# Attention: PSUM banks and hand-off of the first pair's query and key transposes

A Trainium2 kernel in raw Bass, reviewed for correctness before it was run.

## The reference

~~~python
import jax, jax.numpy as jnp
from jax import lax
import numpy as np
D_MODEL = 1024
BATCH = 1
SEQ = 1024
DEPTH = 2
GRID_W = 64
CTX_LEN = 256
EPS = 1e-6
F_GROUPS = 4
F_GDIM = 64
F_WIDTH = F_GROUPS * F_GDIM
NA_HEADS = 8
HEAD_DIM = 64
NA_WIDTH = NA_HEADS * HEAD_DIM
NA_WIN_R = 8
NA_WIN_C = 16
ATTN_SCALE = HEAD_DIM ** -0.5
ROPE_BASE = 10000.0
ROPE_HALF = HEAD_DIM // 2
ROPE_PER_AXIS = HEAD_DIM // 4
CONV_WIDTH = 256
CONV_K = 3
N_BRANCH = 3
COL_F = 0
COL_Q = COL_F + F_WIDTH
COL_K = COL_Q + NA_WIDTH
COL_V = COL_K + NA_WIDTH
COL_CX = COL_V + NA_WIDTH
COL_CB = COL_CX + CONV_WIDTH
COL_CC = COL_CB + CONV_WIDTH
COL_G = COL_CC + CONV_WIDTH
IN_WIDTH = COL_G + N_BRANCH * D_MODEL
N_EXPERTS = 16
N_GROUPS = 4
EXPERTS_PER_GROUP = N_EXPERTS // N_GROUPS
TOPK_GROUPS = 1
TOP_K = 2
D_EXPERT = 512
MOE_BLOCK = 128
kernel_name = 'hybrid_fourier_na_conv_grouped_moe_dit'
def rmsnorm(x, g):
    xf = x.astype(jnp.float32)
    y = xf * lax.rsqrt(jnp.mean(xf * xf, axis=-1, keepdims=True) + EPS)
    return (y * g.astype(jnp.float32)).astype(x.dtype)
def modulate(h, shift, scale):
    return h * (1.0 + scale) + shift
def axial_rope_tables(L, dtype):
    t = jnp.arange(L)
    row = (t // GRID_W).astype(jnp.float32)
    col = (t % GRID_W).astype(jnp.float32)
    inv = jnp.power(ROPE_BASE, -jnp.arange(ROPE_PER_AXIS, dtype=jnp.float32) / ROPE_PER_AXIS)
    ang = jnp.concatenate([row[:, None] * inv, col[:, None] * inv], axis=-1)
    return jnp.cos(ang)[:, None, :].astype(dtype), jnp.sin(ang)[:, None, :].astype(dtype)
def apply_rope(x, cos, sin):
    x1, x2 = x[..., :ROPE_HALF], x[..., ROPE_HALF:]
    return jnp.concatenate([x1 * cos - x2 * sin, x2 * cos + x1 * sin], axis=-1)
def q_heads(pq, qn_g):
    bsz, L, _ = pq.shape
    return rmsnorm(pq.reshape(bsz, L, NA_HEADS, HEAD_DIM), qn_g)
def kv_heads(pkv, kn_g):
    bsz, L, _ = pkv.shape
    k = rmsnorm(pkv[..., :NA_WIDTH].reshape(bsz, L, NA_HEADS, HEAD_DIM), kn_g)
    v = pkv[..., NA_WIDTH:].reshape(bsz, L, NA_HEADS, HEAD_DIM)
    return k, v
def fourier_mix(u):
    bsz, L, _ = u.shape
    ug = u.reshape(bsz, L, F_GROUPS, F_GDIM).astype(jnp.float32)
    f = jnp.fft.fft2(ug, axes=(1, 3), norm='ortho').real
    return f.reshape(bsz, L, F_WIDTH).astype(u.dtype)
def short_conv(xc, bg, cg, conv_w):
    u = cg * xc
    up = jnp.pad(u, ((0, 0), (1, 1), (0, 0)))
    y = conv_w[0] * up[:, :-2] + conv_w[1] * up[:, 1:-1] + conv_w[2] * up[:, 2:]
    return bg * y
def context_attention(q, k, v):
    bsz, L = q.shape[:2]
    s = jnp.einsum('bqhd,bkhd->bhqk', q, k).astype(jnp.float32) * ATTN_SCALE
    p = jax.nn.softmax(s, axis=-1).astype(v.dtype)
    return jnp.einsum('bhqk,bkhd->bqhd', p, v).reshape(bsz, L, NA_WIDTH)
def neighbourhood_attention(q, k, v, k_ctx, v_ctx, rpb):
    bsz, L, H, Dh = q.shape
    rows = L // GRID_W
    wr = min(NA_WIN_R, rows)
    qg = q.reshape(bsz, rows, GRID_W, H, Dh)
    kg = k.reshape(bsz, rows, GRID_W, H, Dh)
    vg = v.reshape(bsz, rows, GRID_W, H, Dh)
    r = jnp.arange(rows)
    row_start = jnp.clip(r - wr // 2, 0, rows - wr)
    row_idx = row_start[:, None] + jnp.arange(wr)[None, :]
    kb = kg[:, row_idx]
    vb = vg[:, row_idx]
    col = jnp.arange(GRID_W)
    col_start = jnp.clip(col - NA_WIN_C // 2, 0, GRID_W - NA_WIN_C)
    col_mask = (col[None, :] >= col_start[:, None]) & (col[None, :] < col_start[:, None] + NA_WIN_C)
    dr = row_idx - r[:, None] + (NA_WIN_R - 1)
    dc = jnp.clip(col[None, :] - col[:, None] + (NA_WIN_C - 1), 0, 2 * NA_WIN_C - 2)
    bias = rpb[:, dr][:, :, :, dc].transpose(1, 3, 0, 2, 4)
    s_loc = jnp.einsum('brqhd,brkwhd->brqhkw', qg, kb).astype(jnp.float32) * ATTN_SCALE
    s_loc = s_loc + bias.astype(jnp.float32)
    s_loc = jnp.where(col_mask[:, None, None, :], s_loc, -jnp.inf)
    s_ctx = jnp.einsum('brqhd,bkhd->brqhk', qg, k_ctx).astype(jnp.float32) * ATTN_SCALE
    n_loc = wr * GRID_W
    s = jnp.concatenate([s_loc.reshape(bsz, rows, GRID_W, H, n_loc), s_ctx], axis=-1)
    p = jax.nn.softmax(s, axis=-1).astype(v.dtype)
    p_loc = p[..., :n_loc].reshape(bsz, rows, GRID_W, H, wr, GRID_W)
    p_ctx = p[..., n_loc:]
    out = (jnp.einsum('brqhkw,brkwhd->brqhd', p_loc, vb)
           + jnp.einsum('brqhk,bkhd->brqhd', p_ctx, v_ctx))
    return out.reshape(bsz, L, NA_WIDTH)
def merge_branches(P, attn, w_f, w_na, w_cv, conv_w, w_o):
    f = fourier_mix(P[..., COL_F:COL_Q])
    y_cv = short_conv(P[..., COL_CX:COL_CB], P[..., COL_CB:COL_CC], P[..., COL_CC:COL_G], conv_w)
    g = jax.nn.sigmoid(P[..., COL_G:])
    g_f = g[..., :D_MODEL]
    g_na = g[..., D_MODEL:2 * D_MODEL]
    g_cv = g[..., 2 * D_MODEL:]
    merged = g_f * (f @ w_f) + g_na * (attn @ w_na) + g_cv * (y_cv @ w_cv)
    return merged @ w_o
def route(h, router_w, router_b):
    n = h.shape[0]
    s = jax.nn.sigmoid((h @ router_w).astype(jnp.float32))
    sb = s + router_b.astype(jnp.float32)
    gscore = lax.top_k(sb.reshape(n, N_GROUPS, EXPERTS_PER_GROUP), 2)[0].sum(-1)
    _, gidx = lax.top_k(gscore, TOPK_GROUPS)
    gmask = jnp.any(gidx[..., None] == jnp.arange(N_GROUPS), axis=1)
    emask = jnp.repeat(gmask, EXPERTS_PER_GROUP, axis=-1)
    _, eidx = lax.top_k(jnp.where(emask, sb, -jnp.inf), TOP_K)
    w = jnp.take_along_axis(s, eidx, axis=-1)
    w = w / jnp.sum(w, axis=-1, keepdims=True)
    return eidx, w
def moe_ffn(h, router_w, router_b, w1, w3, w2):
    n, d = h.shape
    eidx, wts = route(h, router_w, router_b)
    a = n * TOP_K
    flat_e = eidx.reshape(a)
    flat_t = jnp.repeat(jnp.arange(n, dtype=jnp.int32), TOP_K)
    flat_w = wts.reshape(a)
    order = jnp.argsort(flat_e)
    e_s, t_s, w_s = flat_e[order], flat_t[order], flat_w[order]
    counts = jnp.bincount(flat_e, length=N_EXPERTS)
    starts = jnp.cumsum(counts) - counts
    padded = (counts + MOE_BLOCK - 1) // MOE_BLOCK * MOE_BLOCK
    pends = jnp.cumsum(padded)
    pstarts = pends - padded
    dest = pstarts[e_s] + (jnp.arange(a) - starts[e_s])
    n_blk = (a + N_EXPERTS * (MOE_BLOCK - 1) + MOE_BLOCK - 1) // MOE_BLOCK
    p_len = n_blk * MOE_BLOCK
    tok_buf = jnp.full((p_len,), n, dtype=jnp.int32).at[dest].set(t_s)
    w_buf = jnp.zeros((p_len,), h.dtype).at[dest].set(w_s.astype(h.dtype))
    blk_e = jnp.minimum(jnp.searchsorted(pends, jnp.arange(n_blk) * MOE_BLOCK, side='right'), N_EXPERTS - 1)
    h_pad = jnp.concatenate([h, jnp.zeros((1, d), h.dtype)], axis=0)
    xb = h_pad[tok_buf].reshape(n_blk, MOE_BLOCK, d)
    def expert_block(args):
        xblk, e = args
        return (jax.nn.silu(xblk @ w1[e]) * (xblk @ w3[e])) @ w2[e]
    yb = lax.map(expert_block, (xb, blk_e)).reshape(p_len, d)
    out = jnp.zeros((n + 1, d), h.dtype).at[tok_buf].add(yb * w_buf[:, None])
    return out[:n]
def setup_inputs(seed: int = 0) -> dict:
    key = jax.random.key(seed)
    ks = jax.random.split(key, 24)
    D = D_MODEL
    def nrm(k, shape, scale):
        return jax.random.normal(k, shape, jnp.float32) * scale
    return {
        'x': nrm(ks[0], (BATCH, SEQ, D), 1.0),
        'c': nrm(ks[1], (BATCH, D), 1.0),
        'ctx': nrm(ks[2], (BATCH, CTX_LEN, D), 1.0),
        'c_ctx': nrm(ks[3], (D,), 1.0),
        'ada_w': nrm(ks[4], (DEPTH, D, 6 * D), 0.5 * D ** -0.5),
        'ada_b': nrm(ks[5], (DEPTH, 6 * D), 0.02),
        'norm1_g': 1.0 + nrm(ks[6], (DEPTH, D), 0.05),
        'w_in': nrm(ks[7], (DEPTH, D, IN_WIDTH), D ** -0.5),
        'qn_g': 1.0 + nrm(ks[8], (DEPTH, HEAD_DIM), 0.05),
        'kn_g': 1.0 + nrm(ks[9], (DEPTH, HEAD_DIM), 0.05),
        'rpb': nrm(ks[10], (DEPTH, NA_HEADS, 2 * NA_WIN_R - 1, 2 * NA_WIN_C - 1), 0.2),
        'conv_w': nrm(ks[11], (DEPTH, CONV_K, CONV_WIDTH), CONV_K ** -0.5),
        'w_f': nrm(ks[12], (DEPTH, F_WIDTH, D), F_WIDTH ** -0.5),
        'w_na': nrm(ks[13], (DEPTH, NA_WIDTH, D), NA_WIDTH ** -0.5),
        'w_cv': nrm(ks[14], (DEPTH, CONV_WIDTH, D), CONV_WIDTH ** -0.5),
        'w_o': nrm(ks[15], (DEPTH, D, D), D ** -0.5),
        'norm2_g': 1.0 + nrm(ks[16], (DEPTH, D), 0.05),
        'router_w': nrm(ks[17], (D, N_EXPERTS), D ** -0.5),
        'router_b': nrm(ks[18], (N_EXPERTS,), 0.01),
        'w1': nrm(ks[19], (DEPTH, N_EXPERTS, D, D_EXPERT), D ** -0.5),
        'w3': nrm(ks[20], (DEPTH, N_EXPERTS, D, D_EXPERT), D ** -0.5),
        'w2': nrm(ks[21], (DEPTH, N_EXPERTS, D_EXPERT, D), D_EXPERT ** -0.5),
    }
def reference(x, c, ctx, c_ctx, ada_w, ada_b, norm1_g, w_in, qn_g, kn_g, rpb, conv_w, w_f, w_na, w_cv, w_o,
              norm2_g, router_w, router_b, w1, w3, w2):
    bsz, L, d = x.shape
    cos, sin = axial_rope_tables(L, x.dtype)
    sc = jax.nn.silu(c)
    scc = jax.nn.silu(c_ctx)
    for l in range(DEPTH):
        last = l == DEPTH - 1
        mod = (sc @ ada_w[l] + ada_b[l])[:, None, :]
        mod_c = scc @ ada_w[l] + ada_b[l]
        sh1, sc1, g1, sh2, sc2, g2 = jnp.split(mod, 6, axis=-1)
        csh1, csc1, cg1, csh2, csc2, cg2 = jnp.split(mod_c, 6, axis=-1)
        hc = modulate(rmsnorm(ctx, norm1_g[l]), csh1, csc1)
        if last:
            k_c, v_c = kv_heads(hc @ w_in[l][:, COL_K:COL_CX], kn_g[l])
        else:
            Pc = hc @ w_in[l]
            q_c = q_heads(Pc[..., COL_Q:COL_K], qn_g[l])
            k_c, v_c = kv_heads(Pc[..., COL_K:COL_CX], kn_g[l])
            attn_c = context_attention(q_c, k_c, v_c)
            ctx_new = ctx + cg1 * merge_branches(Pc, attn_c, w_f[l], w_na[l], w_cv[l], conv_w[l], w_o[l])
        h = modulate(rmsnorm(x, norm1_g[l]), sh1, sc1)
        P = h @ w_in[l]
        q = apply_rope(q_heads(P[..., COL_Q:COL_K], qn_g[l]), cos, sin)
        k, v = kv_heads(P[..., COL_K:COL_CX], kn_g[l])
        k = apply_rope(k, cos, sin)
        attn = neighbourhood_attention(q, k, v, k_c, v_c, rpb[l])
        x = x + g1 * merge_branches(P, attn, w_f[l], w_na[l], w_cv[l], conv_w[l], w_o[l])
        h2 = modulate(rmsnorm(x, norm2_g[l]), sh2, sc2).reshape(bsz * L, d)
        if last:
            y = moe_ffn(h2, router_w, router_b, w1[l], w3[l], w2[l])
            x = x + g2 * y.reshape(bsz, L, d)
        else:
            h2c = modulate(rmsnorm(ctx_new, norm2_g[l]), csh2, csc2).reshape(bsz * CTX_LEN, d)
            y = moe_ffn(jnp.concatenate([h2, h2c], axis=0), router_w, router_b, w1[l], w3[l], w2[l])
            x = x + g2 * y[:bsz * L].reshape(bsz, L, d)
            ctx = ctx_new + cg2 * y[bsz * L:].reshape(bsz, CTX_LEN, d)
    return x
_drawn_inputs = setup_inputs
def setup_inputs(seed=0):
    import zlib
    import numpy as np
    out = dict(_drawn_inputs(seed))
    spreads = {}
    factors = {'qn_g': 5.909, 'kn_g': 5.512, 'rpb': 6.499}
    for name, (base, spread) in spreads.items():
        noise = np.random.default_rng([zlib.crc32(name.encode()), seed]).standard_normal(out[name].shape)
        drawn = base * np.exp(spread * noise) if base else spread * noise
        out[name] = __import__('jax').numpy.asarray(drawn.astype(out[name].dtype))
    for name, factor in factors.items():
        out[name] = (out[name] * factor).astype(out[name].dtype)
    return out
~~~

## The kernel before

This version passed the check below.

Parts that the change does not touch are left out, as marked.

~~~python
import concourse.bass as bass
from concourse import mybir
from contextlib import ExitStack
import numpy as np
F32 = mybir.dt.float32
F32R = mybir.dt.float32r
I32 = mybir.dt.int32
ALU = mybir.AluOpType
ACT = mybir.ActivationFunctionType
AX = mybir.AxisListType
P = 128
D = 1024
DEPTH = 2
SEQ = 1024
CTX = 256
GRID_W = 64
ROWS = SEQ // GRID_W
EPS = 1e-6
KD = D // P
NTX = SEQ // P
NT = (SEQ + CTX) // P
TOK = SEQ + CTX
F_WIDTH = 256
HEADS = 8
HD = 64
NAW = HEADS * HD
PAIRS = HEADS // 2
WIN_R = 8
WIN_C = 16
RPB_R = 2 * WIN_R - 1
RPB_C = 2 * WIN_C - 1
BLOCK_R, BLOCK_C = 8, 16
KEY_R, KEY_C = 12, 32
LOCAL = KEY_R * KEY_C
KEY_C0 = (0, 8, 24, 32)
BIAS_OF = (0, 1, 1, 2)
CONV = 256
KS = (0, 256, 768, 1280, 1792, 2560)
EXP = 16
GROUPS = 4
DE = 512
NEG = -1e30
V_C = 0
V_ADAB = V_C + 2 * KD
V_N1 = V_ADAB + DEPTH * 48
V_CONV = V_N1 + DEPTH * KD
V_QG = V_CONV + DEPTH * 6
V_RB = V_QG + DEPTH * 4 * HD
V_N2 = V_RB + EXP
V_TOTAL = V_N2 + DEPTH * KD
C_ID = 0
C_DFT = C_ID + P
C_DCTX = C_DFT + 4 * P
C_SEL = C_DCTX + 4 * CTX
C_ALT = C_SEL + 2
C_TOTAL = C_ALT + 2
ARENA = 51904
A_X = 0
A_H = A_X + NT * D
A_ATT = A_H + NT * D
A_FT = A_ATT + 4 * TOK
A_YC = A_FT + 2 * TOK
A_R = A_YC + 2 * TOK
A_U = ARENA - NT * F_WIDTH
A_W13 = A_H
A_QK = A_R + 12288
BIAS_SLOT = 2 * LOCAL + CTX
class Count:
    def __init__(self, sem, base=0):
        self.sem, self.base, self.n = sem, base, 0
    def up(self, instruction, by=1):
        instruction.then_inc(self.sem, by)
        self.n += by
        return instruction
    def now(self):
        return self.base + self.n
def hybrid_backbone(nc, a, out):
    with ExitStack() as es:
        def sb(name, shape, dt=F32):
            return es.enter_context(nc.sbuf_tensor(name, shape, dt))
        wide = [es.enter_context(nc.psum_tensor(f"wide{i}", [P, 1024], F32)) for i in range(2)]
        banks = [w[:, 512 * i:512 * i + 512] for w in wide for i in range(2)]
        banks += [es.enter_context(nc.psum_tensor(f"bank{i}", [P, 512], F32))[:] for i in range(4, 8)]
# ... lines 84 to 93 left out
        state = dict(
            nc=nc, a=a, out=out, banks=banks, wide=wide, vec=vec, mod=mod, scale1=scale1, ident=ident, eps=eps_col,
            silu=silu, select=select, squares=squares,
            slot_info=nc.dram_tensor("slot_info", [SLOTS, 2], I32).ap(),
            h2_rows=nc.dram_tensor("h2_rows", [TOK + P, D], F32).ap(),
            acc=nc.dram_tensor("acc", [TOK + P, D], F32).ap(),
            q_rows=nc.dram_tensor("q_rows", [TOK, NAW], F32).ap(),
            k_rows=nc.dram_tensor("k_rows", [TOK, NAW], F32).ap(),
            x_rows=nc.dram_tensor("x_rows", [TOK, D], F32).ap(),
            v_rows=nc.dram_tensor("v_rows", [TOK, NAW], F32).ap(),
            mod_rows=nc.dram_tensor("mod_rows", [DEPTH, 2, 2 * D], F32).ap(),
            gain_rows=nc.dram_tensor("gain_rows", [2 * DEPTH, D], F32).ap(),
# ... lines 106 to 113 left out
        def sem(name):
# ... lines 115 to 117 left out
            return stage_semaphores.enter_context(
                nc.semaphore(f"{name}_{names['stage']}", num=sets[names["stage"] % 2][n]))
        def pool_dma_sem(name):
            names["pool"] += 1
            return es.enter_context(nc.semaphore(f"{name}_{names['stage']}", num=sets[1][-1] + names["pool"]))
# ... lines 123 to 155 left out
STAGE_SEMS = 66
CAP = TOK
SLOTS = EXP * CAP + P
PLAN_EXPERT = 0
PLAN_START = 48
PLAN_USED = 96
PLAN_BEFORE = 97
PLAN = 120
RT_TRI = 0
RT_THR = RT_TRI + P
RT_IOTA = RT_THR + NT
RT_DESC = RT_IOTA + EXP
RT_START = RT_DESC + EXP
RT_UPTO = RT_START + EXP
RT_ROW = RT_UPTO + EXP
RT_FOLD = RT_ROW + 1
RT_SLOT = RT_FOLD + EXP
RT_TOK = RT_SLOT + P
RT_TOTAL = RT_TOK + NT
RW = 32
def split_product(pe, out, left, right, first, last):
    pe.matmul(out, left[0], right[0], start=first, stop=False)
    pe.matmul(out, left[0], right[1], start=False, stop=False)
    return pe.matmul(out, left[1], right[0], start=False, stop=last)
def keep_turning(s, pe, bank, count):
    for _ in range(count):
        pe.matmul(bank[:, 0:P], s["ident"][:], s["ident"][:], start=True, stop=True)
def tiles_of(rows, k, t0, tn):
    return rows[:, t0 // P:(t0 + tn) // P, k, :]
def by_tile(bank):
    return bank.rearrange("p (t n) -> p t n", n=P)
def apart(eng, passed):
    eng.sem_inc(passed, 1)
class Modulations:
    CH = 12
# ... lines 191 to 239 left out
FIRST_CHUNKS = 4
CONV_CHUNKS = 2
GATE_CHUNKS = 2 * Modulations.CH - FIRST_CHUNKS - CONV_CHUNKS
def norm_row(s, v, w):
    return s["place"]((A_ATT + 3072, w_rows_at()[1][1])[w] + v * D, D)
def norm_columns(s, layer, v, w, h):
    src = (s["scale1"][:], s["mod"][:, layer, 0:KD, :], s["mod"][:, layer - 1, 5 * KD:6 * KD, :])[v]
    return [src[:, 4 * h + j, w:w + 1] for j in range(4)]
def w_rows_at():
    base = (6144, 14336, 6144, 8192), (12288, 18432, 10240, 22528)
    return [[A_ATT + at for at in part] for part in base]
def arrive_and_project(s, layer, last):
    nc, sem, place, part, vec, mod, banks = (s[k] for k in ("nc", "sem", "place", "part", "vec", "mod", "banks"))
    HI, LO, U = part(A_H, NT, KD, P), part(A_X, NT, KD, P), place(A_U, NT, F_WIDTH)
    X, XN = place(A_H, NT, D), place(A_X, NT, D)
    F, Q, K, V = range(4)
# ... lines 256 to 290 left out
    NF = sum(c == F for c, _ in first)
    place_of = {item: n for n, item in enumerate(work)}
    rows = [(v, 1, h) for v in (2, 0, 1) for h in range(2)]
    NR = len(rows)
# ... lines 295 to 303 left out
    UNITS = 2 * KD + KD // 2
# ... lines 305 to 356 left out
    with nc.Block() as block:
# ... lines 358 to 422 left out
        def _(pe):
# ... lines 424 to 490 left out
            def product(n):
                c, t = work[n]
                m = n - N1
                if m < 0:
                    bank = bank_of(n)
                    if n >= 4:
                        was = work[n - 4][0]
# ... lines 498 to 505 left out
                else:
                    bank = (4 + m) % 8
                    if m == 0:
                        pe.wait_ge(s_lo, 2 * NT)
# ... lines 510 to 518 left out
                for k in range(KD):
                    if t == 0 and m >= 0:
                        pe.wait_ge(s_whi, split_at[c] + k + 1)
                        pe.wait_ge(s_wlo, split_at[c] + k + 1)
                    mm = split_product(pe, banks[bank][:, 0:width[c]], (HI[:, t, k, :], LO[:, t, k, :]),
                                       (whi[c][:, k], wlo[c][:, k]), k == 0, k == KD - 1)
                mm.then_inc(s_mm, 1)
# ... lines 526 to 699 left out
        def _(dve):
# ... lines 701 to 751 left out
            def modulate_unit(u):
                dve.wait_ge(s_turn, u + 1)
                for j, (to, of) in enumerate(zip(columns_of(full[u % 2], u), columns_of(banks[5 + u % 2][:], u))):
                    dve.wait_ge(s_kept, chunk_of(u) + j + 1)
                    gain, shift = gain_and_shift(u, j)
                    dve.tensor_scalar(to, of, gain, shift, ALU.mult, ALU.add).then_inc(s_full, 1)
            def leave_unit(u):
                dve.wait_ge(s_full, passed(u))
# ... lines 760 to 811 left out
            RQ = V_QG + layer * 4 * HD
# ... lines 813 to 857 left out
        def _(pool):
            RQ = V_QG + layer * 4 * HD
# ... lines 860 to 887 left out
FOLD = NTX // 2
FOLD2 = FOLD // 2
SERIES = ((0, FOLD2, SEQ // 8), (FOLD2 * (SEQ // 8), FOLD2, SEQ // 8), (FOLD * (SEQ // 8), FOLD, SEQ // 4))
TABLE = FOLD * (SEQ // 8) + FOLD * (SEQ // 4)
# ... lines 892 to 895 left out
def folded_rows(s):
    rows = s["place"](A_U, NT, F_WIDTH)
    sums = s["place"](A_R + 3 * KD * P + TABLE + FOLD2 * F_WIDTH, FOLD, F_WIDTH)
    return s["place"](A_R + 3 * KD * P + TABLE, FOLD2, F_WIDTH), sums, rows[:, FOLD:NTX]
def half_spectrum(s, pe, bank, ct, table):
    twice, sums, odd = folded_rows(s)
    for (at, tiles, n), rows, c0 in zip(SERIES, (twice, sums[:, FOLD2:FOLD], odd), (0, SEQ // 8, SEQ // 4)):
        for t in range(tiles):
            mm = pe.matmul(bank[:, c0:c0 + n], rows[:, t, ct * P:(ct + 1) * P], table[:, at + t * n:at + (t + 1) * n],
                           start=t == 0, stop=t == tiles - 1)
    return mm
def conv_branch(s, layer, last):
    nc, sem, place, vec, banks = s["nc"], s["sem"], s["place"], s["vec"], s["banks"]
    part = s["part"]
    HI, LO, YC = part(A_H, NT, KD, P), part(A_X, NT, KD, P), place(A_YC, 2, TOK)
    W = 3 * P
# ... lines 912 to 915 left out
    U = place(A_U, NT, F_WIDTH)
    at = A_ATT + 4096 + 512
    UW = TOK + 4
# ... lines 919 to 924 left out
    if layer == 0:
        ada = Modulations(s, FIRST_CHUNKS, CONV_CHUNKS, [place(A_ATT, KD, 512)],
                          place(A_ATT + 4096, 512))
        ada_at = {5: 0, 12: 1}
    segs = [(0, SEQ, 0)] + ([] if last else [(SEQ, CTX, SEQ + 2)])
    s_ahead, s_sine, s_fold = sem("cosines_loaded"), sem("sines_loaded"), sem("rows_folded")
    s_whi, s_wlo, s_mm, s_zero = sem("weights_hi"), sem("weights_lo"), sem("conv_product"), sem("conv_zeros")
    s_x, s_g, s_u, s_y = sem("conv_x"), sem("conv_gate"), sem("conv_u"), sem("conv_y")
    NW = len(spans)
# ... lines 934 to 1051 left out
def fourier_branch(s, layer, last):
    nc, sem, place, banks = s["nc"], s["sem"], s["place"], s["banks"]
    U, FT = place(A_U, NT, F_WIDTH), place(A_FT, 2, TOK)
    H = SEQ // 2
    at = A_R
    at += 8192
    small = place(at, 4, P)
    dctx = place(at + 512, 2, 2, CTX)
    ab = place(at + 1536, 4, 512)
    s_qk = sem("attention_inputs_loaded")
    NL = 1 + NTX + (0 if last else 1) + 2
# ... lines 1063 to 1069 left out
    with nc.Block() as block:
        @block.sync
        def _(sp):
# ... lines 1073 to 1075 left out
            sp.dma_start(alt, consts[:, C_ALT:C_ALT + 2]).then_inc(s_small, 16)
            sp.dma_start(dctx, consts[:, C_DCTX:C_DCTX + 4 * CTX].rearrange("p (a b c) -> p a b c", b=2, c=CTX))\
                .then_inc(s_small, 16)
            load_queries_and_keys(s, sp, 0, last, s_qk, s_qk)
# ... lines 1080 to 1082 left out
        def _(pe):
            def over_tokens(bank, n, ct, tiles, rhs):
                for m, t in enumerate(tiles):
                    mm = pe.matmul(banks[bank][:, 0:n], U[:, t, ct * P:(ct + 1) * P], rhs(m), start=m == 0,
                                   stop=m == len(tiles) - 1)
                mm.then_inc(s_mm, 1)
# ... lines 1089 to 1103 left out
            if not last:
                for w in range(2):
                    for ct in range(2):
                        if w == 1 and ct == 1:
                            pe.wait_ge(s_f, 5)
                        over_tokens(2 * w + ct, CTX, ct, range(NTX, NT), lambda m: dctx[:, m, w, :])
                pe.wait_ge(s_ab, 12)
                pe.wait_ge(s_odd, 2)
                for ct in range(2):
                    for w in range(2):
                        mm = pe.matmul(banks[4 + ct][:, 0:CTX], small[:, 2 + w, :], ab[:, 2 * w + ct, 0:CTX],
                                       start=w == 0, stop=w == 1)
                    mm.then_inc(s_fm, 1)
        @block.scalar
        def _(act):
            for i in range(4):
# ... lines 1120 to 1123 left out
                in_order = ab[:, i, :].rearrange("p (m e) -> p e m", e=4)
                bank = banks[(6, 7, 2, 3)[i]][:, 0:H]
                act.activation(in_order[:, 0:4:2], bank[:, 0:H // 2].rearrange("p (e m) -> p e m", e=2), ACT.Copy)\
                    .then_inc(s_ab, 1)
                act.activation(ab[:, i, :].rearrange("p (m e) -> p e m", e=2)[:, 1], bank[:, H // 2:H], ACT.Copy)\
                    .then_inc(s_ab, 1)
            for ct in range(2):
# ... lines 1131 to 1134 left out
            if not last:
                for i in range(4):
                    act.wait_ge(s_mm, 5 + i)
                    act.activation(ab[:, i, 0:CTX], banks[i][:, 0:CTX], ACT.Copy).then_inc(s_ab, 1)
                act.wait_ge(s_ab, 12)
        @block.vector
        def _(dve):
# ... lines 1142 to 1149 left out
            if not last:
                for ct in range(2):
                    dve.wait_ge(s_fm, 4 + ct)
                    dve.tensor_copy(FT[:, ct, SEQ:TOK], banks[4 + ct][:, 0:CTX]).then_inc(s_f, 1)
            dve.wait_ge(s_f, 5 if last else 7)
def attention_inputs(s):
    place = s["place"]
    qs, ks = place(A_QK, NT, P), place(A_QK + TOK, NT, P)
    return qs, ks, [place(A_QK + 2 * TOK + i * BIAS_SLOT, BIAS_SLOT) for i in range(3)]
def load_queries_and_keys(s, sp, pair, last, q_loaded, k_loaded):
    qs, ks, _ = attention_inputs(s)
    cols = slice(pair * P, (pair + 1) * P)
    sp.dma_start(ks, s["k_rows"][:, cols].rearrange("(t p) d -> p t d", p=P)).then_inc(k_loaded, 16)
    for rb in range(2):
        rows = s["q_rows"][rb * 512:(rb + 1) * 512, cols].rearrange("(r b c) d -> b r c d", r=BLOCK_R, b=4)
        for cb in range(4):
            sp.dma_start(qs[:, 4 * rb + cb], rows[cb]).then_inc(q_loaded, 16)
    if not last:
        sp.dma_start(qs[:, NTX:NT], s["q_rows"][SEQ:TOK, cols].rearrange("(t p) d -> p t d", p=P)).then_inc(q_loaded, 16)
def load_bias_rows(s, sp, layer, pair, k, loaded):
    to = attention_inputs(s)[2][(pair * 6 + k) % 3]
    for h in range(2):
        c0 = h * (LOCAL + CTX)
        sp.dma_start(to[:, c0:c0 + LOCAL], s["a"]["bias"][layer, pair, k, :, h]).then_inc(loaded, 16)
def attention(s, layer, last):
    nc, sem, place, banks, wide, ident = s["nc"], s["sem"], s["place"], s["banks"], s["wide"], s["ident"]
    ATT = place(A_ATT, PAIRS, TOK)
    at = A_R
    VW = [place(at + b * 18 * P, 16, P) for b in range(2)]
    VC = [place(at + b * 18 * P + 16 * P, 2, P) for b in range(2)]
    at += 36 * P
    QT = [place(at + b * 2 * TOK, TOK) for b in range(2)]
    KT = [place(at + b * 2 * TOK + TOK, TOK) for b in range(2)]
    at += 4 * TOK
    KEYS = LOCAL + CTX
    pr = [[place(at + (2 * b + h) * KEYS, KEYS) for h in range(2)] for b in range(2)]
    at += 4 * KEYS
    qs, ks, bias = attention_inputs(s)
    at = A_QK + 2 * TOK + 3 * BIAS_SLOT
    PT = 11 * P
    pt = [place(at + b * PT, PT) for b in range(2)]
    at += 2 * PT
    st = [place(at + b * 8, 8) for b in range(4)]
    NB = 8
    PER = NB if last else NB + 2
    tiles = [(pair, j) for pair in range(PAIRS) for j in range(PER)]
    N = len(tiles)
    steps = []
    for pair in range(PAIRS):
        if pair == 0:
            steps += [("turn", 0, 0), ("turn", 0, 1)]
        for j in range(PER):
            steps.append(("tile", pair * PER + j, 0))
            if j in (4, 5) and pair + 1 < PAIRS:
                steps.append(("turn", pair + 1, j - 4))
    load_of = [0, 1, 1, 2, 3, 4, 4, 5]
    last_user = [0, 2, 3, 4, 6, 7]
    s_zero, s_q, s_k = sem("bias_zeros"), sem("q_loaded"), sem("k_loaded")
    s_v = [sem(f"v_loaded_{b}") for b in range(2)]
    s_bias = [sem(f"bias_loaded_{i}") for i in range(3)]
    s_kt, s_qc, s_kc = sem("qk_turned"), sem("q_copied"), sem("k_copied")
    s_sc, s_bi, s_nm = sem("scores"), sem("biased"), sem("neg_max")
    s_pr, s_ri = sem("probs"), sem("inverse_sums")
    s_t = [sem(f"probs_turned_{i}") for i in range(3)]
    s_c = [sem(f"turned_copied_{i}") for i in range(3)]
    s_pv, s_at, s_ahead = sem("weighted"), sem("normalised"), sem("gate_weights_loaded")
    NQD = NB + (0 if last else 1)
    def local(n):
        return tiles[n][1] < NB
    def groups_of(n, h):
        pair, j = tiles[n]
        ctx = [VC[pair % 2][:, m, h * 64:(h + 1) * 64] for m in range(2)]
        if not local(n):
            return ctx
        rb, cb = divmod(j, 4)
        near = [VW[pair % 2][:, cb * 4 + rb + g, h * 64:(h + 1) * 64] for g in range(3)]
        return near + ctx if h == 0 else ctx + near
    def turned(n, h, m):
        b = pt[n % 2]
        if m == 4:
            return b[:, (8 + h) * P:(9 + h) * P]
        return b[:, (4 * h + m) * P:(4 * h + m + 1) * P]
    with nc.Block() as block:
        @block.sync
        def _(sp):
            s["clear_last"](sp)
            def load_qk(pair):
                sp.wait_ge(s_kt, 4 * pair)
                load_queries_and_keys(s, sp, pair, last, s_q, s_k)
            def load_v(pair, w):
                b, cols = pair % 2, slice(pair * P, (pair + 1) * P)
                if w == 0:
                    if pair >= 2:
                        sp.wait_ge(s_pv, (pair - 1) * PER)
                    sp.dma_start(VC[b], s["v_rows"][SEQ:TOK, cols].rearrange("(t p) d -> p t d", p=P))\
                        .then_inc(s_v[b], 16)
                grid = s["v_rows"][0:SEQ, cols].rearrange("(r c) d -> r c d", c=GRID_W)
# ... lines 1247 to 1262 left out
            for pair in range(PAIRS):
                more = pair + 1 < PAIRS
                for k in range(6):
                    if pair or k >= 3:
                        load_bias(pair, k)
                    if more and k == (3 if pair == 0 else 0):
                        load_qk(pair + 1)
                    if more and k >= 2:
                        load_v(pair + 1, k - 2)
            sp.wait_ge(s_kt, 4 * PAIRS)
            load_gate_weights(s, sp, layer, 0, 0, 0, s_ahead)
            sp.wait_ge(s_ahead, 16)
        @block.gpsimd
        def _(pool):
            for i in range(3):
                pool.memset(bias[i][:, LOCAL:LOCAL + CTX], 0.0).then_inc(s_zero, 1)
            pool.wait_ge(s_zero, 3)
        @block.tensor
        def _(pe):
            def turn(pair, half):
                if half == 0:
                    if pair == 1:
                        keep_turning(s, pe, banks[0], 8)
                    pe.wait_ge(s_q, 16 * NQD * (pair + 1))
                    pe.wait_ge(s_k, 16 * (pair + 1))
                q_tiles = range(8, NTX if last else NT) if half else range(8)
                k_tiles = range(8, NT) if half else range(8)
                for bank, src, of in ((0, qs, q_tiles), (2, ks, k_tiles)):
                    for i, t in enumerate(of):
                        mm = pe.transpose(banks[bank + i // 4][:, i % 4 * P:(i % 4 + 1) * P], src[:, t], ident[:])
                    if of:
                        mm.then_inc(s_kt, 1)
                    else:
                        pe.sem_inc(s_kt, 1)
            def scores(n):
                pair, j = tiles[n]
                q, k = QT[pair % 2], KT[pair % 2]
                parts = [[], []]
                if local(n):
                    rb, cb = divmod(j, 4)
                    grid = k[:, 0:SEQ].rearrange("p (r c) -> p r c", c=GRID_W)
                    near = grid[:, 4 * rb:4 * rb + KEY_R, KEY_C0[cb]:KEY_C0[cb] + KEY_C]
                    parts[0] = [(0, LOCAL, near[0:64]), (LOCAL, P, k[0:64, SEQ:SEQ + P]),
                                (LOCAL + P, P, k[0:64, SEQ + P:TOK])]
                    parts[1] = [(0, CTX, k[64:128, SEQ:TOK]), (CTX, 256, near[64:128, 0:8]),
                                (CTX + 256, P, near[64:128, 8:12])]
                else:
                    parts = [[(0, CTX, k[64 * h:64 * h + 64, SEQ:TOK])] for h in range(2)]
                for m in range(len(parts[0])):
                    for h in range(2):
                        c0, w, keys = parts[h][m]
                        mm = pe.matmul(wide[h][:, c0:c0 + w], q[64 * h:64 * h + 64, j * P:(j + 1) * P], keys,
                                       start=True, stop=True)
                mm.then_inc(s_sc, 1)
            def turn_probs(n):
                k = KEYS // P if local(n) else CTX // P
                for h in range(2):
                    pe.wait_ge(s_pr, 2 * n + h + 1)
# ... lines 1321 to 1326 left out
            def turn_rest(n):
                k = KEYS // P if local(n) else CTX // P
                pe.wait_ge(s_ri, n + 1)
                if n:
# ... lines 1331 to 1333 left out
                        pe.transpose(banks[6][:, h * P:(h + 1) * P], pr[n % 2][h][:, 4 * P:5 * P], ident[:])
                ri = st[n % 4][:, 6:8].unsqueeze(2).broadcast_to([P, 2, 64])
                for h in range(2):
                    mm = pe.matmul(banks[6][64 * h:64 * h + 64, 2 * P:3 * P], ri[:, h], ident[:], start=True, stop=True)
                mm.then_inc(s_t[2], 1)
            def weigh(n):
                pair = tiles[n][0]
                if tiles[n][1] == 0:
                    pe.wait_ge(s_v[pair % 2], 16 * 17 * (pair // 2 + 1))
                for i in range(3):
                    pe.wait_ge(s_c[i], n + 1)
                if n:
                    pe.wait_ge(s_at, n)
                v = [groups_of(n, h) for h in range(2)]
                k = len(v[0])
                for m in range(k):
                    for h in range(2):
                        mm = pe.matmul(banks[7][64 * h:64 * h + 64, 0:P], v[h][m], turned(n, h, m), start=m == 0,
                                       stop=m == k - 1)
                mm.then_inc(s_pv, 1)
            done, turns = 0, 0
            for step, (what, i, half) in enumerate(steps):
                keys_in_scores = step > 0 and steps[step - 1][0] == "turn"
                if what == "tile" and keys_in_scores and i >= 1:
                    turn_probs(i - 1)
                if done:
                    pe.wait_ge(s_bi, 2 * done)
                if turns:
                    pe.wait_ge(s_qc, turns)
                    pe.wait_ge(s_kc, turns)
                if what == "turn":
                    turn(i, half)
                    turns += 1
                    continue
                scores(i)
                done += 1
                if i >= 1:
                    if not keys_in_scores:
                        turn_probs(i - 1)
                    turn_rest(i - 1)
                if i >= 2:
                    weigh(i - 2)
            turn_probs(N - 1)
            turn_rest(N - 1)
            weigh(N - 2)
            weigh(N - 1)
            pe.wait_ge(s_bi, 2 * N)
            keep_turning(s, pe, banks[0], 3)
        @block.vector
        def _(dve):
            def copy_keys(pair, half, turns):
                dve.wait_ge(s_kt, 2 * turns + 2)
                if half:
                    dve.tensor_copy(KT[pair % 2][:, SEQ:TOK], banks[2][:, 0:CTX]).then_inc(s_kc, 1)
                else:
                    dve.tensor_copy(KT[pair % 2][:, 0:SEQ], wide[1][:]).then_inc(s_kc, 1)
            def add_bias(n):
                x = st[n % 4]
                pair, j = tiles[n]
                w = KEYS if local(n) else CTX
                dve.wait_ge(s_sc, n + 1)
                if n >= 2:
                    dve.wait_ge(s_t[2], n - 1)
                for h in range(2):
                    if local(n):
                        load = pair * 6 + load_of[j]
                        if h == 0:
                            dve.wait_ge(s_bias[load % 3], 32 * (load // 3 + 1))
                        to_add = bias[load % 3][:, h * LOCAL:h * LOCAL + KEYS]
                    else:
                        to_add = bias[0][:, LOCAL:KEYS]
                    dve.tensor_tensor_reduce(out=pr[n % 2][h][:, 0:w], in0=wide[h][:, 0:w], in1=to_add, scale=1.0,
                                             scalar=-3e38, op0=ALU.add, op1=ALU.max,
                                             accum_out=x[:, h:h + 1]).then_inc(s_bi, 1)
                    dve.wait_ge(s_bi, 2 * n + h + 1)
                    dve.tensor_scalar(x[:, 2 + h:3 + h], x[:, h:h + 1], -1.0, None, ALU.mult).then_inc(s_nm, 1)
            def invert(n):
                x = st[n % 4]
                dve.wait_ge(s_pr, 2 * n + 2)
                dve.reciprocal(x[:, 6:8], x[:, 4:6]).then_inc(s_ri, 1)
            def copy_turned(n):
                w = 512 if local(n) else CTX
                dve.wait_ge(s_t[1], n + 1)
                if n >= 2:
# ... lines 1418 to 1433 left out
            dve.wait_ge(s_zero, 3)
            turns = 0
            for what, i, half in steps:
                if what == "turn":
                    copy_keys(i, half, turns)
                    turns += 1
                    continue
                if i >= 1:
                    invert(i - 1)
                add_bias(i)
                if i >= 1:
                    copy_turned(i - 1)
                if i >= 2:
                    normalise(i - 2)
            invert(N - 1)
            copy_turned(N - 1)
            normalise(N - 2)
            normalise(N - 1)
            dve.wait_ge(s_at, N)
        @block.scalar
        def _(act):
            def copy_queries(pair, half, turns):
                act.wait_ge(s_kt, 2 * turns + 1)
                if not half:
                    act.activation(QT[pair % 2][:, 0:SEQ], wide[0][:], ACT.Copy).then_inc(s_qc, 1)
                elif last:
                    act.sem_inc(s_qc, 1)
                else:
                    act.activation(QT[pair % 2][:, SEQ:TOK], banks[0][:, 0:CTX], ACT.Copy).then_inc(s_qc, 1)
            def exponentials(n, h):
                x = st[n % 4]
                w = KEYS if local(n) else CTX
                act.wait_ge(s_nm, 2 * n + h + 1)
                act.activation(pr[n % 2][h][:, 0:w], pr[n % 2][h][:, 0:w], ACT.Exp, bias=x[:, 2 + h:3 + h],
                               accum_out=x[:, 4 + h:5 + h]).then_inc(s_pr, 1)
            def copy_first(n):
                w = 512 if local(n) else CTX
                act.wait_ge(s_t[0], n + 1)
                if n >= 2:
                    act.wait_ge(s_pv, n - 1)
                act.activation(pt[n % 2][:, 0:w], banks[4][:, 0:w], ACT.Copy).then_inc(s_c[0], 1)
            def copy_rest(n):
                c = slice(0, 3 * P) if local(n) else slice(2 * P, 3 * P)
                act.wait_ge(s_t[2], n + 1)
                act.activation(pt[n % 2][:, 8 * P + c.start:8 * P + c.stop], banks[6][:, c], ACT.Copy).then_inc(s_c[2], 1)
            turns = 0
            for what, i, half in steps:
                if what == "turn":
                    copy_queries(i, half, turns)
                    turns += 1
                    continue
                if i >= 1:
                    copy_first(i - 1)
                exponentials(i, 0)
                if i >= 1:
                    copy_rest(i - 1)
# ... lines 1490 to 1493 left out
GATE_KS = (2, 2, 4)
GATE_AT = (0, 2 * KD + 6, KD + 2)
GATE_SLOT = 3072
WO_AHEAD = 8
# ... lines 1498 to 1511 left out
def gates_and_merge(s, layer, last):
    nc, sem, place, banks, part = s["nc"], s["sem"], s["place"], s["banks"], s["part"]
    HI, LO = part(A_H, NT, KD, P), part(A_X, NT, KD, P)
    MERGED = merged_rows(s, last)
    ROW = SEQ if last else TOK
# ... lines 1517 to 1526 left out
    NS = len(spans)
    RING = 4 if last else 3
# ... lines 1529 to 1552 left out
    ADA_BEFORE = (0, 6, 14)
# ... lines 1554 to 1603 left out
    with nc.Block() as block:
# ... lines 1605 to 1638 left out
        def _(pe):
            pe.sem_inc(s_bm, NS)
            def body(q, i, b, modulate, ahead):
                ks, whi, wlo = GATE_KS[q], slot_hi[q][b], slot_lo[q][b]
                for span, (t0, tn) in enumerate(spans):
                    pair = (b * NS + span) % RING
# ... lines 1645 to 1656 left out
                    pe.wait_ge(s_slo, q * NS + span + 1)
                    for k in range(ks):
                        mm = split_product(pe, banks[2 * pair + 1][:, 0:tn], (whi[:, KD + k, :], wlo[:, KD + k, :]),
                                           (src_hi[q][:, k, t0:t0 + tn], src_lo[q][:, k, t0:t0 + tn]), k == 0, k == ks - 1)
                    mm.then_inc(s_bm, 1)
                    if modulate and span == 2:
# ... lines 1663 to 1836 left out
        def _(pool):
# ... lines 1838 to 1860 left out
            pool.wait_ge(s_mg, 1 + 16 * NS)
def broadcast_columns(s, pe, columns, bank):
    for j, col in enumerate(columns):
        mm = pe.matmul(bank[:, j * P:(j + 1) * P], col.broadcast_to([P, P]), s["ident"][:], start=True, stop=True)
    return mm
def mix_and_route(s, layer, last):
    nc, sem, place, vec, mod, banks, part = (s[k] for k in ("nc", "sem", "place", "vec", "mod", "banks", "part"))
    NQ = NTX if last else NT
    NW = 1 if last else 2
    MERGED, MLO, MHI = merged_rows(s, last), part(A_R, KD, SEQ if last else TOK), part(A_H, NT, KD, P)
# ... lines 1871 to 1893 left out
    S, M, OH = ([cell(*dims) for _ in range(2)] for dims in ((2, EXP), (2, EXP), (2, 2 * EXP)))
    MS = [cell(EXP) for _ in range(2)]
# ... lines 1896 to 1936 left out
    FIRST = int(last)
# ... lines 1938 to 1942 left out
    QK = KD // 2
# ... lines 1944 to 1947 left out
    with nc.Block(no_gpsimd_drain=True) as block:
# ... lines 1949 to 2219 left out
        def _(dve):
            step = Count(s_c)
            def do(instruction):
                step.up(instruction)
                dve.wait_ge(s_c, step.now())
            def leave_weights(h, k):
                dve.wait_ge(s_whi, h * KD + k + 1)
# ... lines 2227 to 2440 left out
def experts(s, layer, last):
    nc, sem, place, banks, part, vec = (s[k] for k in ("nc", "sem", "place", "banks", "part", "vec"))
    MAXB = ((SEQ if last else TOK) * 2 + EXP * (P - 1)) // P
    ROUNDS = MAXB // 2
# ... lines 2445 to 2461 left out
    COPIES = 1 if last else 2
    plan = s["plan"]
    ident = s["ident"]
    PIECES = 4
    PK = 2 * KD // PIECES
# ... lines 2467 to 2504 left out
    with nc.Block(no_gpsimd_drain=True) as block:
        @block.sync
        def _(sp):
# ... lines 2508 to 2585 left out
            if not last:
                used = sp.value_load(plan[0:1, PLAN_USED:PLAN_USED + 1], min_val=1, max_val=MAXB)
                R = sp.snap(used // 2)
# ... lines 2589 to 2596 left out
        def _(pe):
            pe.sem_inc(s_h1, 1)
            pe.sem_inc(s_h3, 1)
            pe.sem_inc(s_y, 2)
            def turn_slots(half, b, n):
                if half == 0:
                    pe.wait_ge(s_xb[b], n // 2 * 16 + 16)
                pe.wait_ge(s_xh, n * 4 + (2 * half + 2))
                for j in range(4):
                    mm = pe.transpose(banks[half][:, j * P:(j + 1) * P],
                                      xb[b][:, (4 * half + j) * P:(4 * half + j + 1) * P], ident[:])
                mm.then_inc(s_tx, 1)
            def up(a, b, e, slot, between=None):
# ... lines 2610 to 2678 left out
            R = pe.snap(used // 2)
# ... lines 2680 to 2698 left out
        def _(act):
# ... lines 2700 to 2712 left out
            for b in range(2):
                act.dma_start(toadd[b][:], s["slot_info"][EXP * CAP:EXP * CAP + P]).then_inc(s_is[b], 16)
            def copy_turned(half, b, n):
                act.wait_ge(s_tx, n * 2 + (half + 1))
                for to in (xraw[b], xhi[b]):
                    act.activation(to[:, 4 * half:4 * half + 4].rearrange("p a b -> p (a b)"), banks[half][:], ACT.Copy)\
                        .then_inc(s_xh, 1)
            def silu(n):
# ... lines 2721 to 2769 left out
            R = act.snap(used // 2)
# ... lines 2771 to 2784 left out
        def _(dve):
# ... lines 2786 to 2800 left out
            def leave_second():
                for half in range(2):
                    dve.wait_ge(s_xh, 2 * half + 10)
                    at = slice(4 * half, 4 * half + 4)
                    dve.tensor_tensor(xlo[1][:, at], xraw[1][:, at], xhi[1][:, at].bitcast(F32), ALU.subtract)\
                        .then_inc(s_xl, 1)
# ... lines 2807 to 2839 left out
            if not last:
# ... lines 2841 to 2848 left out
                pieces = [(0, F_WIDTH, slice(0, KD))] + [(3, NAW, slice(k, k + 4)) for k in (0, 4)]
                for i, (c, n, ks) in enumerate(pieces):
                    raw, hi, lo = place(raw_at[c], KD, n), part(hi_at[c], KD, n), part(raw_at[c], KD, n)
                    dve.wait_ge(s_ahead[min(i, 1) + 1], 16)
                    if i:
                        dve.wait_ge((s_room, s_ended)[i - 1], 1)
                    if i == 2:
                        scale_next()
                    dve.tensor_copy(hi[:, ks], raw[:, ks]).then_inc(s_nhi, 1)
                    dve.wait_ge(s_nhi, i + 1)
                    dve.tensor_tensor(lo[:, ks], raw[:, ks], hi[:, ks].bitcast(F32), ALU.subtract).then_inc(s_nlo, 1)
                dve.wait_ge(s_nlo, len(pieces))
                dve.wait_ge(s_sc, 2)
        @block.gpsimd
        def _(pool):
            pool.sem_inc(s_g, 1)
            pool.sem_inc(s_xl, 2)
            def leave_turned(half, b, n):
                pool.wait_ge(s_xh, n * 4 + (2 * half + 6))
                at = slice(4 * half, 4 * half + 4)
                pool.tensor_tensor(xlo[b][:, at], xraw[b][:, at], xhi[b][:, at].bitcast(F32), ALU.subtract)\
                    .then_inc(s_xl, 1)
# ... lines 2871 to 2929 left out
            R = pool.snap(used // 2)
# ... lines 2931 to 2946 left out
def _constants():
    c = np.zeros((P, C_TOTAL), np.float32)
    c[:, C_ID:C_ID + P] = np.eye(P)
    angle = 2 * np.pi * (np.outer(np.arange(64), np.arange(64)) % 64) / 64
    for i, length in enumerate((SEQ, CTX)):
        for j, m in enumerate((np.cos(angle), -np.sin(angle))):
            m = m / np.sqrt(length * 64)
            at = C_DFT + (2 * i + j) * P
            c[0:64, at:at + 64] = m
            c[64:128, at + 64:at + 128] = m
    angle = 2 * np.pi * (np.outer(np.arange(CTX), np.arange(CTX)) % CTX) / CTX
    d = np.stack([np.cos(angle), np.sin(angle)]).reshape(2, 2, P, CTX).transpose(2, 1, 0, 3)
    c[:, C_DCTX:C_DCTX + 4 * CTX] = d.reshape(P, 4 * CTX)
    c[:, C_SEL:C_SEL + 2] = np.arange(P)[:, None] % 32 == np.arange(2)
    c[:, C_ALT:C_ALT + 2] = 1 - 2 * (np.arange(P)[:, None] % 2)
# ... lines 2962 to 2968 left out
    dft = []
    for first, step, tiles in ((0, 4, FOLD2), (2, 4, FOLD2), (1, 2, FOLD)):
        angle = 2 * np.pi * (np.outer(np.arange(tiles * P), np.arange(first, SEQ // 2, step)) % SEQ) / SEQ
        part = np.stack([np.cos(angle), np.sin(angle)])
        dft.append(part.reshape(2, tiles, P, -1).transpose(0, 2, 1, 3).reshape(2, P, -1))
# ... lines 2974 to 3007 left out
def kernel(**inputs):
# ... lines 3009 to 3056 left out
    for name, v in data.items():
        v = np.ascontiguousarray(v)
        feeds[f"in_{name}"] = v
        aps[name] = nc.dram_tensor(f"in_{name}", v.shape, mybir.dt.from_np(v.dtype), kind="ExternalInput").ap()
    out = nc.dram_tensor("out_x", (1, TOK + P, D), F32, kind="ExternalOutput").ap()
# ... lines 3062 to 3064 left out
~~~

## The change

The first head pair's queries and keys are transposed in two halves before any score can be computed. The change places the second half's outputs in banks 4 and 6, which nothing uses yet, through a helper `turned_bank`. The tensor engine then need not wait for the first half's copies out of banks 0 to 3 before turning the second half. Later pairs keep banks 0 and 2 and their existing waits.

~~~diff
--- before.py
+++ after.py
@@ -1215,8 +1215,10 @@
     s_pv, s_at, s_ahead = sem("weighted"), sem("normalised"), sem("gate_weights_loaded")
     NQD = NB + (0 if last else 1)
     def local(n):
         return tiles[n][1] < NB
+    def turned_bank(pair, half):
+        return 4 if pair == 0 and half else 0
     def groups_of(n, h):
         pair, j = tiles[n]
         ctx = [VC[pair % 2][:, m, h * 64:(h + 1) * 64] for m in range(2)]
         if not local(n):
@@ -1286,9 +1288,10 @@
                     pe.wait_ge(s_q, 16 * NQD * (pair + 1))
                     pe.wait_ge(s_k, 16 * (pair + 1))
                 q_tiles = range(8, NTX if last else NT) if half else range(8)
                 k_tiles = range(8, NT) if half else range(8)
-                for bank, src, of in ((0, qs, q_tiles), (2, ks, k_tiles)):
+                base = turned_bank(pair, half)
+                for bank, src, of in ((base, qs, q_tiles), (base + 2, ks, k_tiles)):
                     for i, t in enumerate(of):
                         mm = pe.transpose(banks[bank + i // 4][:, i % 4 * P:(i % 4 + 1) * P], src[:, t], ident[:])
                     if of:
                         mm.then_inc(s_kt, 1)
@@ -1357,9 +1360,9 @@
                 if what == "tile" and keys_in_scores and i >= 1:
                     turn_probs(i - 1)
                 if done:
                     pe.wait_ge(s_bi, 2 * done)
-                if turns:
+                if turns and step > 1:
                     pe.wait_ge(s_qc, turns)
                     pe.wait_ge(s_kc, turns)
                 if what == "turn":
                     turn(i, half)
@@ -1383,9 +1386,10 @@
         def _(dve):
             def copy_keys(pair, half, turns):
                 dve.wait_ge(s_kt, 2 * turns + 2)
                 if half:
-                    dve.tensor_copy(KT[pair % 2][:, SEQ:TOK], banks[2][:, 0:CTX]).then_inc(s_kc, 1)
+                    dve.tensor_copy(KT[pair % 2][:, SEQ:TOK], banks[turned_bank(pair, 1) + 2][:, 0:CTX])\
+                        .then_inc(s_kc, 1)
                 else:
                     dve.tensor_copy(KT[pair % 2][:, 0:SEQ], wide[1][:]).then_inc(s_kc, 1)
             def add_bias(n):
                 x = st[n % 4]
@@ -1458,9 +1462,10 @@
                     act.activation(QT[pair % 2][:, 0:SEQ], wide[0][:], ACT.Copy).then_inc(s_qc, 1)
                 elif last:
                     act.sem_inc(s_qc, 1)
                 else:
-                    act.activation(QT[pair % 2][:, SEQ:TOK], banks[0][:, 0:CTX], ACT.Copy).then_inc(s_qc, 1)
+                    act.activation(QT[pair % 2][:, SEQ:TOK], banks[turned_bank(pair, 1)][:, 0:CTX], ACT.Copy)\
+                        .then_inc(s_qc, 1)
             def exponentials(n, h):
                 x = st[n % 4]
                 w = KEYS if local(n) else CTX
                 act.wait_ge(s_nm, 2 * n + h + 1)
~~~

## The check

The check is the build for the chip, then a run in the instruction-level simulator with its race detector on. The run must end, and the outputs must be finite and agree with the reference within bounds. The ways it can end:

A. it passes
B. a data race: two accesses to the same memory (SBUF, PSUM or DRAM) that nothing orders, a PSUM bank conflict among them
C. a semaphore race: a wait that different increments can meet, or an increment or clear that is not ordered with a wait and can change what the wait sees
D. deadlock or hang: instructions wait on each other for ever, whether the build finds the cycle, the simulator stops, or the run times out
E. NaN or inf turns up in an output or on the way
F. wrong values: finite, but they differ from the reference by more than the check allows
G. a read of memory that was never written or still holds another tile's data, or an access out of bounds
H. the build refuses the kernel: no space, an operand or instruction that the hardware rules do not allow, or a check of the builder such as low-precision accumulation
I. the chip stops the program with an error

## The review, before the run

**Banks.** `turned_bank` returns 4 only for pair 0, half 1.
- Half 0 still writes banks 0–1 (queries) and 2–3 (keys). Half 1 now writes bank 4 (queries, layer 0 only) and bank 6 (keys).
- Both readers moved with it: `banks[turned_bank(pair, 1)]` on the scalar engine and `banks[turned_bank(pair, 1) + 2]` on the vector engine.
- The first later writer of banks 0–3 is `scores(0)`. Banks 4 and 6 are next written by `turn_probs(0)` and `turn_rest(0)`. All come after step 2, where `turns and step > 1` waits for `s_qc` and `s_kc` to reach 2. Safe.
- Use of these banks by the Fourier branch lies in an earlier `nc.Block`. Safe.

**Shapes and destinations.** Two tiles of 128 columns fill `0:CTX` of one bank. The halves go to disjoint columns of `QT` and `KT`. Safe.

**Source reload.** `load_qk(1)` waits for `s_kt` at 4. That needs all four increments, including the final key transpose. Safe.

**Semaphore `s_kt`, layer 0.** There are four increments, all attached to transposes: q half 0, k half 0, q half 1, k half 1. PE matmuls complete in program order. Thresholds 1 and 3 (scalar) and 2 and 4 (vector) each name one increment. Running ahead is harmless here.

**Semaphore `s_kt`, last layer.** This is the least trustworthy place.
- `q_tiles = range(8, NTX if last else NT)` is empty for half 1, so the code takes `pe.sem_inc(s_kt, 1)`. That increment is not attached to a transpose.
- The Trainium skill's PSUM page says semaphore ops run on the sequencer, which waits only for earlier instructions to be dispatched, not completed.
- Before the change, step 1 waited for `s_qc` and `s_kc` at 1. Those follow the copies, which follow `s_kt` at 1 and 2, so the bare increment was always the third.
- Now `turns and step > 1` is false at step 1, and nothing stands between half 0's sixteen transposes and the bare increment. PE's queue is 64 deep, so all sixteen can still be queued or running when it fires.

With numbers, one legal order is: bare increment, `s_kt` = 1; query transposes finish, 2; key transposes finish, 3; half 1 keys finish, 4.
- `act.wait_ge(s_kt, 2 * turns + 1)` with `turns` = 0 asks for 1. The bare increment alone meets it, and the scalar engine copies `wide[0]` while PE is still writing banks 0–1.
- `dve.wait_ge(s_kt, 2 * turns + 2)` asks for 2. The bare increment plus the query increment meet it, and `wide[1]` is read before the key transposes land.

So the waits at 1 and 2 can be met by different increments. The resulting PSUM races on banks 0–3 follow from that. The count still ends at 4, so there is no deadlock.

**Semaphore `s_qc`, last layer.** The scalar engine's own `act.sem_inc(s_qc, 1)` can now also precede completion of the half 0 copy. The first wait on `s_qc` is at 2 and needs both increments, so that value is sound.

**Later pairs, last layer.** The two turns are separated by a tile, and the `s_qc`/`s_kc` waits remain in force. The bare increment is ordered there.

**Numerics and legality.** Same transposes, same dtype, one bank per output. Nothing new for the builder to refuse.

The remaining doubt is whether the simulator orders a bare PE increment behind unfinished matmuls, which would let this pass. A second doubt is whether the detector reports the premature PSUM read before the semaphore ambiguity.

A 19%, B 21%, C 53%, D 1%, E 1%, F 2%, G 2%, H 1%, I 0%.

Forecast: C

## The result

The version failed with a semaphore race.

~~~text
SemaphoreRace: Activation (I-19272) waits for semaphore $108 qk_turned_10 >= 1, which can be met by PE (I-17293) (incremented it to 1) and also by PE (I-17293) (incremented it to 1), PE (I-17301) (incremented it to 2), PE (I-17302) (incremented it to 3), PE (I-17304) (incremented it to 4): on hardware the wait may pass after either.
~~~

## The repair

A later version passed the same check. Against the failing version:

~~~diff
--- before.py
+++ after.py
@@ -1288,21 +1288,19 @@
                     pe.wait_ge(s_q, 16 * NQD * (pair + 1))
                     pe.wait_ge(s_k, 16 * (pair + 1))
                 q_tiles = range(8, NTX if last else NT) if half else range(8)
                 k_tiles = range(8, NT) if half else range(8)
                 base = turned_bank(pair, half)
                 for bank, src, of in ((base, qs, q_tiles), (base + 2, ks, k_tiles)):
                     for i, t in enumerate(of):
                         mm = pe.transpose(banks[bank + i // 4][:, i % 4 * P:(i % 4 + 1) * P], src[:, t], ident[:])
                     if of:
-                        mm.then_inc(s_kt, 1)
-                    else:
-                        pe.sem_inc(s_kt, 1)
+                        mm.then_inc(s_kt, 1 if q_tiles else 2)
             def scores(n):
                 pair, j = tiles[n]
                 q, k = QT[pair % 2], KT[pair % 2]
                 parts = [[], []]
                 if local(n):
                     rb, cb = divmod(j, 4)
                     grid = k[:, 0:SEQ].rearrange("p (r c) -> p r c", c=GRID_W)
                     near = grid[:, 4 * rb:4 * rb + KEY_R, KEY_C0[cb]:KEY_C0[cb] + KEY_C]
                     parts[0] = [(0, LOCAL, near[0:64]), (LOCAL, P, k[0:64, SEQ:SEQ + P]),
~~~

## Why

**What the change removed.** Each call of `turn` raises `s_kt` twice. When a half has query tiles, the increment sits on the last transpose with `mm.then_inc(s_kt, 1)`. When it has none, the code takes `pe.sem_inc(s_kt, 1)`, which is attached to no transpose. In the last layer, half 1 has `q_tiles = range(8, NTX if last else NT)` = `range(8, 8)`, so the bare form is used.

Before the change, step 1 waited for `s_qc` and `s_kc` at 1. Those values follow the two copies, and the copies follow `s_kt` at 1 and 2. The bare increment was therefore always the third. With `if turns and step > 1:` the wait is skipped at step 1. `done` is 0 there as well, and `turn` has its own waits only for half 0. Nothing on PE then separates half 0's transposes from the bare increment.

**Counting out the message.** The four PE instructions named fit the last layer's first pair, taking PE numbers as consecutive:
- I-17293: the last of 8 query transposes.
- I-17301: the last of 8 key transposes, 8 numbers on.
- I-17302: the next number, the bare `sem_inc`.
- I-17304: the second of half 1's two key transposes.

In layer 0, half 1 has two query transposes, so the gaps would be 8, 2, 2 instead of 8, 1, 2.

The Activation wait for 1 is `act.wait_ge(s_kt, 2 * turns + 1)` with `turns` = 0. It guards the copy out of `wide[0]`. The simulator saw the values 1 to 4 in code order. Because I-17302 is not held behind the transposes, it could come first, and `>= 1` would then say nothing about the query transposes. The vector engine's wait for 2 has the same weakness: the bare increment and I-17293 together meet it. The message shown does not name that wait.

**The repair.** The `else` branch with `pe.sem_inc(s_kt, 1)` is gone, and the remaining line becomes `mm.then_inc(s_kt, 1 if q_tiles else 2)`. When half 1 has no queries, the count goes 1, 2, 4, and every increment sits on a transpose. Transposes finish in program order, so 1 can only be reached by the query transposes and 2 only by the key transposes. Thresholds 3 and 4 are both met by the last key transpose. The total per pair stays 4, so `sp.wait_ge(s_kt, 4 * pair)` and the later pairs' thresholds still hold.

This cures the fault, since the early copies now depend on finished transposes. It also keeps the aim of the change: step 1 still does not wait, and half 1 still writes bank 6 in the last layer. Both parts of the edit, the dropped `else` branch and the count of 2, belong to the cure. `turned_bank` and the moved banks are untouched, and so is `act.sem_inc(s_qc, 1)`; none of these had to change to pass.

**Not settled.** The message's second group lists all four increments without marking which one it objects to. The bare increment is picked out by the code and by the repair, which removes it, moves its count onto the last key transpose and still lets PE run ahead. No run shows wrong data from this version.

## On a chip

It could do harm. The Trainium skill's PSUM page says semaphore ops run on the sequencer, which waits only for earlier instructions to be dispatched, so the scalar or vector engine could read banks 0–3 while PE still writes them; that page reports such overlaps as `PSUM_COLLISION` with wrong data in the reader. This rests on that page and the code, as no chip run is shown.

## The review in hindsight

The review was right on letter and cause. The deciding step was treating the last layer separately from layer 0 and asking what kind of instruction raises `s_kt` when `q_tiles` is empty. It noted that the increment "is not attached to a transpose" and that "Before the change, step 1 waited for `s_qc` and `s_kc` at 1", so a wait that looked like protection for the banks had also been ordering the increments.

It then wrote out a legal order with the bare increment first and found that the scalar wait for 1 could be met by it. That is the wait the tool reported. It also judged `act.sem_inc(s_qc, 1)` sound, because the first wait on `s_qc` is at 2; the repaired version keeps that line and passes. No real flaw shows in the result.

## What to carry to other kernels

When a wait is removed because buffers no longer overlap, check what else it ordered, above all the increments of a semaphore that several thresholds count. A bare `sem_inc` that stands in for missing work is not ordered behind the engine's unfinished instructions, so with nothing else in between it can supply a count that belongs to real work. Here the missing count was folded into the next real instruction; before doing the same, check that this instruction does not itself depend on something that waits for that count. Trace each variant, such as the last layer, where a loop range becomes empty.
